# A change to a kernel

A Trainium2 kernel in Tile. Each change is traced through the code before it is run; then its result is given, and at the end why.

## The inputs

From the reference program:

~~~python
D_MODEL = 2048
BATCH = 1
SEQ = 256
DEPTH = 2
S5_WIDTH = D_MODEL
S5_GROUP = 16
S5_GROUPS = S5_WIDTH // S5_GROUP
S5_STATE = 64
S5_DT_MIN = 1e-3
S5_DT_MAX = 1e-1
ATT_HEADS = 16
ATT_HEAD_DIM = D_MODEL // ATT_HEADS
Q_LORA = 512
KV_LORA = 512
IDX_HEADS = 16
IDX_DIM = 128
IDX_TOPK = 256
Q_BLOCK = 128
DSA_IN_WIDTH = Q_LORA + KV_LORA + IDX_DIM + IDX_HEADS
REL_BUCKETS = 32
REL_MAX_DIST = 128
MOE_GROUPS = 4
MOE_PER_GROUP = 8
MOE_EXPERTS = MOE_GROUPS * MOE_PER_GROUP
MOE_TOPK = 2
MOE_FF = 256
DN_ALPHA = (2 * DEPTH) ** 0.25
DN_BETA = (8 * DEPTH) ** -0.25
N_S5_LAYERS = (DEPTH + 1) // 2
N_DSA_LAYERS = DEPTH // 2
LN_EPS = 1e-5
RMS_EPS = 1e-6
kernel_name = "hybrid_s5_dsa_hmoe_deepnorm"
~~~

The reference program's inputs, by name, type and shape:

~~~text
x: float32 [1, 256, 2048]
rel_bias: float32 [32, 16]
s5_w_in: float32 [1, 2048, 2048]
s5_a_re: float32 [1, 128, 64]
s5_a_im: float32 [1, 128, 64]
s5_log_dt: float32 [1, 128]
s5_b_re: float32 [1, 128, 64, 16]
s5_b_im: float32 [1, 128, 64, 16]
s5_c_re: float32 [1, 128, 16, 64]
s5_c_im: float32 [1, 128, 16, 64]
s5_d: float32 [1, 128, 16]
s5_w_glu: float32 [1, 2048, 2048]
s5_w_out: float32 [1, 2048, 2048]
dsa_w_in: float32 [1, 2048, 1168]
dsa_q_norm: float32 [1, 512]
dsa_kv_norm: float32 [1, 512]
dsa_w_uq: float32 [1, 512, 2048]
dsa_w_qidx: float32 [1, 512, 2048]
dsa_w_uk: float32 [1, 16, 128, 512]
dsa_w_uv: float32 [1, 16, 512, 128]
dsa_w_out: float32 [1, 2048, 2048]
moe_w_group: float32 [2, 2048, 4]
moe_b_group: float32 [2, 4]
moe_w_expert: float32 [2, 2048, 32]
moe_b_expert: float32 [2, 32]
moe_w_gate: float32 [2, 32, 2048, 256]
moe_w_up: float32 [2, 32, 2048, 256]
moe_w_down: float32 [2, 32, 256, 2048]
ln_mix_g: float32 [2, 2048]
ln_mix_b: float32 [2, 2048]
ln_ffn_g: float32 [2, 2048]
ln_ffn_b: float32 [2, 2048]
~~~

## The kernel

This version passes the check below. Parts that the changes do not touch are left out, as marked.

~~~python
import itertools
import math
from contextlib import ExitStack
import concourse.bass as bass
import concourse.tile as tile
from concourse import mybir
from concourse.bass import ds
from concourse._compat import with_exitstack
F32 = mybir.dt.float32
F32R = mybir.dt.float32r
BF16 = mybir.dt.bfloat16
I32 = mybir.dt.int32
AF = mybir.ActivationFunctionType
OP = mybir.AluOpType
AX = mybir.AxisListType
D = 2048
L = 256
P = 128
KC = D // P
CB = 512
NBLK = D // CB
# ... lines 22 to 31 left out
RMS_EPS = 1e-6
HEADS = 16
TOPK = 64
NEXP = 32
CAP = 32
WCAP = 64
NQ = NEXP // 4
FF = 256
# ... lines 40 to 45 stand in the diff
    return bass.AP(tensor=ap.tensor, offset=ap.offset + offset, ap=dims)
@with_exitstack
def kernel_body(ctx: ExitStack, tc: tile.TileContext, A, out):
    nc = tc.nc
    V, S, G, T = nc.vector, nc.scalar, nc.gpsimd, nc.tensor
    const = ctx.enter_context(tc.tile_pool(name="const", bufs=1))
    ringp = ctx.enter_context(tc.tile_pool(name="ring", bufs=RING))
    accp = ctx.enter_context(tc.tile_pool(name="accp", bufs=1, reuse_waits="tile"))
    def mm(o, l, r, start, stop):
        T.matmul(o, l, r, start=start, stop=stop)
    def keep_warm(p, n):
        for _ in range(n):
# ... lines 58 to 64 left out
        V.tensor_tensor(dst[1], src, dst[0].bitcast(F32), op=OP.subtract)
# ... lines 66 to 70 left out
            sh = [x.rearrange("p (a b) -> p a b", a=src.shape[1]) for x in t]
        parts(src, sh)
        return t
    def new_acc():
        accs.append(accp.tile([P, 2, D], F32, name="acc", tag="acc"))
    plan = []
    issued = []
    spare, spare_pool, last_spare = set(), [None], {}
# ... lines 79 to 85 stand in the diff
    taken = [0]
    def take():
        t = issued[taken[0]]
        taken[0] += 1
        return t
    def col_block(w, cols, rows_p, rows_c):
        def f(t):
            nc.sync.dma_start(t.rearrange("p (c n) -> p c n", c=KC),
                              dram(w, cols, [[rows_p, P], [rows_c, KC], [1, CB // 2]]))
        return f
    between = []
    def w_in_first(t):
        for k in range(2):
            nc.sync.dma_start(t.rearrange("p (c n) -> p c n", c=KC)[:, 8 * k:8 * k + 8],
                              dram(A["s5_w_in"], k * 8 * D, [[KC * D, P], [D, 8], [1, CB // 2]]))
            while between:
                between.pop(0)()
    def w_in_blk(b):
        return col_block(A["s5_w_in"], b * 256, KC * D, D)
    def w_glu_blk(b):
        return col_block(A["s5_w_glu"], b * 256, D, P * D)
    def out_blk(w, b, h):
        def f(t):
            nc.sync.dma_start(t.rearrange("p (c n) -> p c n", c=8),
                              dram(w, h * 8 * P * D + b * CB, [[D, P], [P * D, 8], [1, CB]]))
        return f
    def plan_s5():
        plan.append(w_in_first)
        plan.append(w_in_blk(1))
        plan.append(w_in_blk(2))
        for b in range(2):
            plan.append(w_glu_blk(b))
        for b in range(3, 8):
            plan.append(w_in_blk(b))
        for b in range(2, 8):
            plan.append(w_glu_blk(b))
        for b in range(4):
            for h in range(2):
                plan.append(out_blk(A["s5_w_out"], b, h))
# ... lines 125 to 131 left out
        G.iota(t, pattern=[[1, P]], base=0, channel_multiplier=-1, allow_small_or_imprecise_dtypes=True)
    iota_diff(ident)
    V.tensor_scalar(ident, ident, 0.0, None, op0=OP.is_equal)
    def bucket_runs():
# ... lines 136 to 142 left out
        for i in range(1, 385):
            if i == 384 or arr[i] != arr[st]:
                runs.append((st, i, arr[st]))
# ... lines 146 to 150 left out
    def bias_rows(relT, arr):
        G.dma_start(relT, dram(A["rel_bias"], 0, [[1, HEADS], [HEADS, 32]]))
# ... lines 153 to 156 left out
    def load_x(dst, between=None, apart=P * D, step=D):
        for h in range(2):
            if h and between:
                between()
            nc.sync.dma_start(dst[:, h], dram(A["x"], h * apart, [[step, P], [1, D]]))
    def transpose_x(src, xT, pool, cs, c0=0):
        for c in cs:
            p = pool.tile([P, 512], F32, name="mm")
            for c2 in range(2):
                for h in range(2):
                    T.transpose(p[:, c2 * 256 + h * 128:c2 * 256 + (h + 1) * 128], src[:, h, c + c2::KC], ident)
            S.activation(xT[:, c - c0:c - c0 + 2, :], p.rearrange("p (a b) -> p a b", a=2), AF.Copy)
    def s5():
        with ExitStack() as ph:
            big = ph.enter_context(tc.tile_pool(name="s5big", bufs=2, reuse_waits="tile"))
# ... lines 172 to 177 left out
            pu = ph.enter_context(tc.tile_pool(name="s5u", bufs=1, space=bass.MemoryType.PSUM, reuse_waits="tile"))
# ... lines 179 to 182 left out
            x = big.tile([P, 2, D], F32, name="x", tag="big")
            nc.sync.dma_start(ldt, dram(A["s5_log_dt"], 0, [[2, 64], [1, 2]]))
            def small_loads():
                nc.sync.dma_start(are, dram(A["s5_a_re"], 0, [[128, 64], [1, 128]]))
                nc.sync.dma_start(aim, dram(A["s5_a_im"], 0, [[128, 64], [1, 128]]))
            load_x(x, small_loads, D, 2 * D)
            braw = [small(f"braw{i}", [64, P, GP]) for i in range(2)]
            def load_b():
                for i, n in enumerate(("s5_b_re", "s5_b_im")):
                    nc.sync.dma_start(braw[i], dram(A[n], 0, [[P * GP, 64], [GP, P], [1, GP]]))
            between.append(load_b)
            issue()
# ... lines 195 to 197 left out
            def st_cr(cb, eng):
                cr[cb] = [crp.tile([P, NST], F32, name=f"cr{i}") for i in range(2)]
                for i, n in enumerate(("s5_c_re", "s5_c_im")):
                    eng.dma_start(cr[cb][i], dram(A[n], cb * P * NST, [[NST, P], [1, NST]]))
            for cb in range(3):
                st_cr(cb, nc.sync)
            for _ in range(RING - 1):
                issue()
# ... lines 206 to 276 left out
            keep_warm(pro.tile([P, 512], F32, name="mm"), W_S5[0])
            dt, _ = expm1_exp("dt", ldt, 2, [])
# ... lines 279 to 286 left out
            def to_phi():
                pt = pro.tile([P, 512], F32, name="mm")
                T.transpose(pt[:, 64:128], phi, ident[0:64, 0:64])
# ... lines 290 to 295 left out
            def st_u(cb, c0=0, c1=KC):
                if c0 == 0:
# ... lines 298 to 301 left out
                for c in range(c0, c1):
                    mm(p[:, 0:L], w[:, c, (cb % 2) * 128:(cb % 2 + 1) * 128], xT[:, c, :], c == 0, c == KC - 1)
                if c1 < KC:
                    return
                if cb % 2 == 1:
                    issue()
                uT[cb] = wk.tile([P, L], F32, name="uT", bufs=5)
                S.activation(uT[cb], p[:, 0:L], AF.Copy)
            xT = big.tile([P, KC, L], F32, name="xT", tag="big")
            def x_tr(k):
                transpose_x(x, xT, pro, (2 * k,))
# ... lines 313 to 324 left out
            def st_pb(i, g):
                for k in range(8 * g, 8 * g + 8):
                    T.transpose(pb[i][:, k, :], braw[i][:, :, k], ident[0:64, 0:64])
# ... lines 328 to 347 left out
            pt = pro.tile([P, 512], F32, name="mm")
            for i, q in enumerate((r, kr, ki, ni, nr)):
                T.transpose(pt[:, i * 64:(i + 1) * 64], q, ident[0:64, 0:64])
# ... lines 351 to 356 left out
            wk = late.enter_context(tc.tile_pool(name="s5w", bufs=2, reuse_waits="tile"))
# ... lines 358 to 366 left out
            G.dma_start(d16, dram(A["s5_d"], 0, [[128, 16], [1, 128]]))
# ... lines 368 to 392 left out
            def st_eb(cb):
                for hh in range(2):
                    h = slice(64 * hh, 64 * hh + 64)
                    G.tensor_copy(ebs[cb % 3][h, :, :, hh, :], E[h, :, :, 4 * cb:4 * cb + 4].rearrange("p s i q k -> p (s i) q k"))
# ... lines 397 to 399 left out
            def st_tr(cb):
                p = ptr.tile([P, 512], F32, name="te")
                for s in range(2):
                    for i in range(2):
                        n = (2 * s + i) * 128
                        T.transpose(p[:, n:n + 128], both(cb, s, i), ident)
                pc = ptc[cb] = ptr.tile([P, 512], F32, name="tc")
                for i in range(2):
                    T.transpose(pc[:, i * 128:(i + 1) * 128], ec[cb][i].rearrange("p a b -> p (a b)"), ident)
# ... lines 409 to 472 left out
            def st_y(cb):
                yp = py.tile([P, 512], F32, name="yp")
                T.matmul(yp[:, 0:C2], k0[cb], uT[cb][:, 0:C2], start=True, stop=False, skip_group_check=True)
                for i in range(4):
                    for s in range(2):
                        for q in range(4):
                            o, m = yp[32 * q:32 * q + 32], prods[cb][i][:, q, :]
                            T.matmul(o[:, C2:L] if s else o[:, 1:C2], ct[cb][:, s, i // 2, 32 * q:32 * q + 32],
                                     m if s else m[:, 0:C2 - 1], start=False, stop=i == 3, skip_group_check=True)
# ... lines 482 to 493 left out
            def st_glu(cb, obs):
# ... lines 495 to 497 left out
                for ob in obs:
                    w = wgl[ob // 2]
                    T.matmul(gl[ob // 2][:, ob % 2, :], w[:, cb, (ob % 2) * 128:(ob % 2 + 1) * 128], zT[:, cb, :],
                             start=(cb == 0 and ob % 2 == 0), stop=cb == KC - 1, skip_group_check=True)
            gx = []
            def st_x(i, c0, c1):
                if c0 == 0:
                    gx.append(((ptr if i else pu).tile([P, 2, L], F32, name="te" if i else "u"),
                               take().rearrange("p (c n) -> p c n", c=KC)))
                for c in range(c0, c1):
                    for k in range(2):
                        T.matmul(gx[i][0][:, k, :], gx[i][1][:, c, k * 128:(k + 1) * 128], zT[:, c, :],
                                 start=c + k == 0, stop=c == KC - 1, skip_group_check=True)
# ... lines 511 to 517 left out
            T.transpose(pt[:, 0:16], d16, ident[0:16, 0:16])
# ... lines 519 to 523 left out
            ptr = gs_.enter_context(tc.tile_pool(name="s5tr", bufs=1, side="right", space=bass.MemoryType.PSUM, reuse_waits="tile"))
# ... lines 525 to 594 left out
            for _ in range(NG // 2 + 2):
                issue()
            sT = [big.tile([P, KC, L], F32R, name="sTr", tag="big")]
            tgs = []
            def st_sig(ob, src):
# ... lines 600 to 610 left out
                tgs.append((ob, tg))
            late.close()
            wk = ph.enter_context(tc.tile_pool(name="s5w2", bufs=1, reuse_waits="tile"))
            spl = ph.enter_context(tc.tile_pool(name="s5sp", bufs=3, reuse_waits="tile"))
            sT.append(wk.tile([P, KC, L], F32R, name="sTl"))
            zr, zl = (wk.tile([P, KC, L], F32R, name=n) for n in ("zr", "zl"))
            ws = {}
            NO = (KC - NG - 4) // 2
            def w_split(i):
                if i >= 8 * NO:
                    return
                if i % 8 == 0:
                    ws["w"] = take()
                ws[i] = split(spl, ws["w"][:, (i % 8) * 512:(i % 8 + 1) * 512])
                if i % 8 == 7:
                    issue()
# ... lines 627 to 635 left out
            for o in range(NO):
                pg = pmm.tile([P, 2, L], F32, name="mm")
                for c in range(0, KC, 2):
                    w_split(8 * o + c // 2 + 2)
                    for i, (a, b) in enumerate(((0, 0), (0, 1), (1, 0))):
                        for c2 in range(2):
                            for k in range(2):
                                n = c2 * 256 + k * 128
                                T.matmul(pg[:, k, :], ws[8 * o + c // 2][a][:, n:n + 128], (zr, zl)[b][:, c + c2, :],
                                         start=c + c2 + k + i == 0, stop=c + c2 == KC - 1 and i == 2, skip_group_check=True)
# ... lines 646 to 648 left out
                if o == NO - 1:
                    todo.append(lambda: st_sig(0, None))
                if o == NO - 2:
                    gs_.close()
                    po = [ph.enter_context(tc.tile_pool(name=f"s5po{i}", bufs=2, side="right", space=bass.MemoryType.PSUM,
                                                        reuse_waits="tile")) for i in range(2)]
            return out_proj(lambda c, h: [t[:, c, h * 128:(h + 1) * 128] for t in sT], po, spl, todo)()
    def out_proj(parts_of, pmm, spl, todo=()):
        stt = lnp.tile([P, 2, NBLK, 6], F32, name="ln_st")
        w, ws, po, rest, at = {}, {}, {}, list(todo), [0]
        N = 16 * NBLK
        def w_split(i):
# ... lines 661 to 664 left out
            ws[i] = split(spl, w[0][:, i % 8])
            if i % 8 == 7:
                issue()
        def evac(b, h):
            bs = slice(b * CB, (b + 1) * CB)
            p = po[b][h]
            rest.append(lambda: V.scalar_tensor_tensor(acc[:, h, bs], acc[:, h, bs], ALPHA, p, op0=OP.mult, op1=OP.add))
            rest.append(lambda: V.bn_stats(stt[:, h, b, :], acc[:, h, bs]))
        def products(i, h):
            b, c = divmod(i, 16)
            for x, y in ((0, 0), (1, 0), (0, 1)):
                mm(po[b][h], parts_of(c, h)[x], ws[i][y], c + x + y == 0, c == KC - 1 and y == 1)
        def go(n=N):
            if not ws:
                w_split(0); w_split(1)
            for i in range(at[0], n):
                b, c = divmod(i, 16)
                if c == 0:
                    po[b] = [pmm[b % 2].tile([P, 512], F32, name="mm") for _ in range(2)]
# ... lines 684 to 701 left out
    def newton_rsqrt(v, n, fill=()):
# ... lines 703 to 706 left out
        for _ in range(3):
# ... lines 708 to 715 left out
    def ln_start(stt):
        stt, gbt = stt
        mv, ve = ln_moments(stt)
        return mv, ve, gbt[:, 0:D], gbt[:, D:2 * D]
# ... lines 720 to 735 left out
    def last_norm(stt):
        with ExitStack() as ph:
            one = ph.enter_context(tc.tile_pool(name="fin", bufs=1, reuse_waits="tile"))
            ps = ph.enter_context(tc.tile_pool(name="finp", bufs=1, space=bass.MemoryType.PSUM, reuse_waits="tile"))
# ... lines 740 to 746 left out
            for _ in range(3):
# ... lines 748 to 751 left out
            N = CB
            cs = [slice(c, c + N) for c in range(0, D, N)]
            row = ident[0:1, 0:1].to_broadcast([1, P])
            po = []
            for k, s in enumerate(cs):
                po.append(ps.tile([P, N], F32, name=f"po{k}"))
# ... lines 758 to 761 left out
            def store(h, s):
                nc.sync.dma_start(dram(out, h * P * D + s.start, [[D, P], [1, N]]), acc[:, h, s])
# ... lines 764 to 783 left out
    def gu_part(n, li, e, half):
        def f(t):
            for i in range(2):
                nc.sync.dma_start(t[:, i * D:(i + 1) * D],
                                  dram(A[n], (li * NEXP + e + i) * D * FF + half * 8 * FF, [[KC * FF, P], [1, 8 * FF]]))
        return f
    def dn_cols(li, e, half):
        def f(t):
            for j in range(2):
                nc.sync.dma_start(t[:, j * D:(j + 1) * D].rearrange("p (j n) -> p j n", j=2),
                                  dram(A["moe_w_down"], (li * NEXP + e + j) * FF * D + half * 1024,
                                       [[2 * D, P], [D, 2], [1, 1024]]))
        return f
    def dn_all(li, e):
        def f(t):
            nc.sync.dma_start(t, dram(A["moe_w_down"], (li * NEXP + e) * FF * D, [[2 * D, P], [1, 2 * D]]))
        return f
    def plan_moe(li):
        todo = []
        for qd in range(NQ):
            if qd == NQ - 1:
                at_gb = len(todo)
                todo.append(lambda t: None)
            for half in range(2):
                for n in ("moe_w_gate", "moe_w_up"):
                    for i in range(2):
                        todo.append(gu_part(n, li, 4 * qd + 2 * i, half))
            if qd < NQ - 1:
                for e in range(4):
                    todo.append(dn_all(li, 4 * qd + e))
            else:
                for half in range(2):
# ... lines 816 to 826 stand in the diff
        with ExitStack() as ph:
            pool = lambda st, n, b, **k: st.enter_context(tc.tile_pool(name=n, bufs=b, reuse_waits="tile", **k))
# ... lines 829 to 835 stand in the diff
            plg = pool(ph, "mlg", 1, **PS)
            def sm(name, shape, dtype=F32):
                return one.tile(shape, dtype, name=name)
            gTc = sm("gTc", [P, 2, KC])
            for i, n in enumerate(("ln_mix_g", "ln_mix_b")):
                nc.sync.dma_start(gTc[:, i], dram(A[n], li * D, [[KC, P], [1, KC]]))
            xT = [prp.tile([P, 4, L], F32, name="xTa")]
            plS = prp.tile([P, L], F32, name="plS")
            wr = prp.tile([P, KC, 64], F32, name="wr")
            wex = prp.tile([P, KC, NEXP], F32, name="wex")
            wge = prp.tile([P, KC, 4], F32, name="wge")
            gbT = prp.tile([P, 2, KC], F32, name="gbT")
            wb = prp.tile([P, KC, 44], F32, name="wb")
            xT.append(prp.tile([P, 4, L], F32, name="xTb"))
            xT += xT
            for i, n in enumerate(("ln_mix_g", "ln_mix_b")):
                G.dma_start(gbT[:, i], dram(A[n], li * D, [[4, P], [CB, NBLK], [1, 4]]))
            G.dma_start(wex.rearrange("p c n -> p (c n)"),
                        dram(A["moe_w_expert"], li * D * NEXP, [[4 * NEXP, P], [CB * NEXP, NBLK], [1, 4 * NEXP]]))
            G.dma_start(wge.rearrange("p c n -> p (c n)"), dram(A["moe_w_group"], li * D * 4, [[4 * 4, P], [CB * 4, NBLK], [1, 4 * 4]]))
            G.memset(wr, 0.0)
            for i, t in ((0, wr), (1, wb)):
                if i:
                    G.memset(wb, 0.0)
                for w, a, n in ((wex, 0, 32), (wge, 40, 4)):
                    G.tensor_tensor(t[:, :, a:a + n], w, gbT[:, i, :, None].to_broadcast([P, KC, n]), op=OP.mult)
            rbias = prp.tile([P, 56], F32, name="rbias")
            G.memset(rbias, PAD)
            G.dma_start(rbias[:, 0:32], dram(A["moe_b_expert"], li * 32, [[0, P], [1, 32]]))
            G.dma_start(rbias[:, 40:44], dram(A["moe_b_group"], li * 4, [[0, P], [1, 4]]))
            gs56 = prp.tile([P, 56], F32, name="gs56")
            G.memset(gs56, 0.0)
            ones = prp.tile([P, 1], F32, name="ones")
            G.memset(ones, 1.0)
            sel = prp.tile([P, 56], F32, name="sel")
            G.tensor_tensor(sel, ident[:, 0:56], ident[:, 64:120], op=OP.add)
            sw = prp.tile([P, 8, 2, 44], F32, name="sw")
# ... lines 873 to 876 left out
            gbr = sm("gbr", [8, 2, 256], F32R); gbl = sm("gbl", [8, 2, 256], F32R)
            id8 = sm("id8", [8, 8], F32R)
            slot1 = sm("slot1", [P, WCAP])
            G.iota(slot1, pattern=[[1, WCAP]], base=1, channel_multiplier=0, allow_small_or_imprecise_dtypes=True)
            slotp = sm("slotp", [P, 1])
            for j in range(4):
                G.iota(slotp[CAP * j:CAP * j + CAP], pattern=[[1, 1]], base=1, channel_multiplier=1,
                       allow_small_or_imprecise_dtypes=True)
            identb = sm("identb", [P, P], BF16)
            G.tensor_copy(identb, ident)
            trib = sm("trib", [P, P], BF16)
            G.memset(trib, 1.0)
            G.affine_select(trib, trib, pattern=[[1, P]], compare_op=OP.is_gt, fill=0.0, base=0, channel_multiplier=-1)
            oneb = sm("oneb", [P, P], BF16)
            G.memset(oneb, 1.0)
            lg = sm("lg", [P, 2, 56])
            el, gl = lg[:, :, 0:40], lg[:, :, 40:56]
            rp = sm("rp", [P, 2, 2, 8]); gr8 = sm("gr8", [P, 2, 8])
            for t in (rp, gr8):
                G.memset(t, PAD)
            G.tensor_copy(id8, ident[0:8, 0:8])
            xz = one.tile([P, 2, D], F32, name="xz")
            pl = plg.tile([P, 2, 256], F32, name="pl")
            pjk = pool(pre, "mjk", 2, side="right", **PS)
            junk, plT = (pjk.tile([P, 512], F32, name="junk") for _ in range(2))
            def logits(b):
                for c in range(4 * b, 4 * b + 4):
                    o = 64 * (c % 2)
                    T.matmul(plT[o:o + 64, 0:L], wr[:, c, :], xT[b][:, c % 4, :], start=c < 2, stop=c >= KC - 2,
                             skip_group_check=True)
            mv, ve = ln_moments(stt)
            for b in range(NBLK):
                for c in range(0, 4, 2):
                    p = pmm.tile([P, 512], F32, name="mm")
                    for c2 in range(2):
                        for h in range(2):
                            T.transpose(p[:, c2 * 256 + h * 128:c2 * 256 + (h + 1) * 128],
                                        acc[:, h, b * CB + c + c2:(b + 1) * CB:4], ident)
                    S.activation(xT[b][:, c:c + 2, :], p.rearrange("p (a b) -> p a b", a=2), AF.Copy)
# ... lines 916 to 918 left out
            nm = sm("nm", [P, 2])
# ... lines 920 to 923 left out
            nr = sm("nr", [P, 2])
            V.tensor_tensor(nr, nm, rs, op=OP.mult)
            logits(NBLK - 1)
            def st_z(q, h):
                o = xz[:, h].rearrange("p (c k) -> p c k", c=KC)[:, 4 * q:4 * q + 4]
# ... lines 929 to 935 left out
            S.activation(plS, plT[:, 0:L], AF.Copy)
            for h in range(2):
                mm(pl[:, h, 0:56], plS[:, h * 128:(h + 1) * 128], sel, True, True)
# ... lines 939 to 943 left out
            em8 = sm("em8", [P, 2, 8])
# ... lines 945 to 949 left out
            go = sm("go", [P, 2, 16])
            for h in range(2):
                V.match_replace(go[:, h], gr8[:, h], gl[:, h], 3e38)
            pen = sm("pen", [P, 2, 4])
# ... lines 954 to 959 left out
            er = sm("er", [P, 2, 2, 40])
            for h in range(2):
                V.match_replace(er[:, h, 1], rp[:, h, 1], el[:, h], 3e38)
            m1 = sm("m1", [P, 2, 32]); am = sm("am", [P, 2, 32]); ab = sm("ab", [P, 2, 32], BF16)
            V.tensor_tensor(ab, er[:, :, 1, 0:32], el[:, :, 0:32], op=OP.not_equal)
            V.tensor_tensor(am, er[:, :, 1, 0:32], el[:, :, 0:32], op=OP.not_equal)
            p = pmm.tile([P, 512], F32, name="mm")
# ... lines 967 to 971 left out
            mf = sm("mf", [1, 1]); mi = sm("mi", [1, 1], I32)
            pos = sm("pos", [P, 2, 32])
            V.scalar_tensor_tensor(pos, p[:, 0:64].rearrange("p (a b) -> p a b", a=2), 1.0, am, op0=OP.add, op1=OP.mult)
            keep_warm(junk, 0)
            pt = pl.rearrange("p a b -> p (a b)")
            mm(pt[0:32, 0:128], ab[:, 0], trib, True, True)
            mm(pt[0:32, 128:256], ab[:, 1], trib, True, False)
# ... lines 979 to 986 stand in the diff
                V.tensor_scalar(ngm, gr8[:, :, 0], -1.0, None, op0=OP.mult)
                V.tensor_tensor(dd, em8[:, :, 1], em8[:, :, 0], op=OP.subtract)
                for h in range(2):
                    S.activation(eg[:, h], gl[:, h, 0:4], AF.Exp, bias=ngm[:, h:h + 1], accum_out=gs[:, h:h + 1])
                S.activation(dd, dd, AF.Exp)
                V.tensor_copy(rp[:, :, 0, 0:1], em8[:, :, 0:1])
                for h in range(2):
                    V.match_replace(er[:, h, 0], rp[:, h, 0], el[:, h], 3e38)
                V.tensor_tensor(m1, er[:, :, 0, 0:32], el[:, :, 0:32], op=OP.not_equal)
                V.tensor_scalar(w1, dd, 1.0, None, op0=OP.add)
                V.tensor_tensor(m2, am, m1, op=OP.subtract)
                V.tensor_tensor(w1, w1, gs, op=OP.mult)
                V.reciprocal(w1, w1)
                V.tensor_tensor(w2, w1, dd, op=OP.mult)
                for h in range(2):
                    V.tensor_scalar(m2[:, h], m2[:, h], w2[:, h:h + 1], None, op0=OP.mult)
                for h in range(2):
                    V.scalar_tensor_tensor(gt[:, h], m1[:, h], w1[:, h:h + 1], m2[:, h], op0=OP.mult, op1=OP.add)
                V.tensor_copy(g4[:, :, 0], gt)
                V.tensor_tensor(g4[:, :, 1], gt, g4[:, :, 0].bitcast(F32), op=OP.subtract)
            warm = sm("warm", [P, 1])
            pre.close()
            wk = pool(ph, "mow", 2)
# ... lines 1010 to 1023 stand in the diff
                    for h in range(2):
                        mm(p[:, c * P:(c + 1) * P], xz[:, h, (4 * q + c) * P:(4 * q + c + 1) * P],
                           ohr[:, h].rearrange("p a b -> p (a b)").bitcast(F32), h == 0, h == 1)
                for c in range(4):
                    k = 4 * q + c
                    g, b = gTc[:, 0, k:k + 1], gTc[:, 1, k:k + 1]
                    if first and c % 2:
                        V.tensor_scalar(xs[:, k], p[:, c * P:(c + 1) * P], g, b, op0=OP.mult, op1=OP.add)
                    else:
                        S.activation(xs[:, k], p[:, c * P:(c + 1) * P], AF.Identity, scale=g, bias=b)
            def gslots(ohr, gcols, n):
                p = pmm.tile([P, 512], F32, name="mm")
                i = 0
                for h in range(2):
                    for rl in range(2):
                        mm(p[:, 0:n], ohr[:, h].rearrange("p a b -> p (a b)"), gcols[:, h, rl], i == 0, i == 3)
                        i += 1
                g = wk.tile([P, 1], F32, name="gsl")
                w = P // n
                for e in range(n):
                    V.tensor_copy(g[w * e:w * e + w], p[w * e:w * e + w, e:e + 1])
                return g
# ... lines 1046 to 1054 stand in the diff
                    T.transpose(p[:, j * 128:(j + 1) * 128], hh[:, j::2], ident)
                hT = wk.tile([P, 2, P], F32, name="hT")
                S.activation(hT, p[:, 0:256].rearrange("p (a b) -> p a b", a=2), AF.Copy)
                return hT
            def gb_parts(g, b, f):
                t = wk.tile([P, CB], F32, name="yr", tag="yr")[0:8].rearrange("p (i n) -> p i n", i=2)
                for i, n in enumerate((g, b)):
                    G.dma_start(t[:, i], dram(A[n], li * D, [[256, 8], [1, 256]]))
# ... lines 1063 to 1066 left out
                p = pmm.tile([P, 512], F32, name="mm")
                for j in range(2):
                    for src in (gbr, gbl):
                        mm(p[:, j * 256:(j + 1) * 256], id8[:, 2 * b + j:2 * b + j + 1].to_broadcast([8, P]), src[:, i],
                           src is gbr, src is gbl)
                return p
            def residual(k):
                b, i = divmod(k, 2)
                p = spread_blk(b, i)
                for h in range(2):
                    a = acc[:, h, b * CB:(b + 1) * CB]
# ... lines 1078 to 1084 stand in the diff
                        V.tensor_tensor(a, a, t, op=OP.add)
            def spread(t, i):
                for b in range(NBLK):
# ... lines 1088 to 1094 stand in the diff
                yd = pyd.tile([P, 512], F32, name="yd")
                for j in range(2):
                    for e in range(4):
                        mm(yd[CAP * e:CAP * e + CAP, :], hT[:, j, CAP * e:CAP * e + CAP],
                           w(e, j, b), j == 0, j == 1)
                return y_parts(yd)
            def spread_out(ps, y, sc, h, start=True, stop=True):
                for i in range(2):
                    mm(ps, sc[:, h * 128:(h + 1) * 128], y[i], start and i == 0, stop and i == 1)
            def scatter(y, sc, b, h, first=False):
                ps = psc.tile([P, 512], F32, name="ps")
                spread_out(ps, y, sc, h)
                bs = slice(b * CB, (b + 1) * CB)
                if first:
                    V.tensor_copy(acc[:, h, bs], ps)
                else:
                    V.tensor_tensor(acc[:, h, bs], acc[:, h, bs], ps, op=OP.add)
            ohs, xss, gsl, scs, hTs = {}, {}, {}, {}, {}
            ohs[0] = onehot(pos[:, :, 0:4], 4)
# ... lines 1114 to 1119 stand in the diff
                ohs[qd] = onehot(pos[:, :, 4 * qd:4 * qd + 4], 4)
                xss[qd] = xs_tile()
            def st_small(qd):
                p = pmm.tile([P, 512], F32, name="mm")
                for e in range(4):
                    mm(p[CAP * e:CAP * e + CAP, 0:L], identb[0:NEXP, 4 * qd + e:4 * qd + e + 1].to_broadcast([NEXP, CAP]), posT,
                       True, True)
                scs[qd] = wk.tile([P, L], F32R, name="sc")
                V.tensor_scalar(scs[qd], p[:, 0:L], slotp, None, op0=OP.is_equal)
                gsl[qd] = gslots(ohs[qd], g4[:, :, :, 4 * qd:4 * qd + 4], 4)
            def gate_up(qd, half, during=None):
                for k in range(2):
                    w = [take().rearrange("p (e c f) -> p e c f", e=2, c=8) for _ in range(2)]
                    for c in range(8):
                        for e in range(4):
                            es = slice(CAP * e, CAP * e + CAP)
                            T.matmul(gu[es, k * FF:(k + 1) * FF], xss[qd][:, 8 * half + c, es], w[e // 2][:, e % 2, c, :],
# ... lines 1137 to 1143 stand in the diff
                    y, qd, b = pend[0]
                    for h in halves:
                        scatter(y, scs[qd], b, h, first=qd == 0)
                    if halves[-1]:
                        pend.clear()
            def st_down(qd):
                last = qd == NQ - 1
                n = 2 if last else 4
                for b in range(NBLK):
                    if b % n == 0:
                        at = taken[0]
                        if last:
                            t = [take().rearrange("p (e j n) -> p e j n", e=2, j=2) for _ in range(2)]
                            w = lambda e, j, b, t=t: t[e // 2][:, e % 2, j, b % 2 * CB:(b % 2 + 1) * CB]
                        else:
                            t = [take().rearrange("p (j n) -> p j n", j=2) for _ in range(4)]
                            w = lambda e, j, b, t=t: t[e][:, j, b * CB:(b + 1) * CB]
                    y = down(hTs[qd], w, b)
                    if b % n == n - 1:
                        for i in range(len(t)):
                            if at + i not in last_spare[li]:
                                issue()
                    settle()
                    if last and b:
                        st_stats(b - 1)
                    pend.append((y, qd, b))
            def st_stats(b):
                for h in range(2):
                    V.bn_stats(stt[:, h, b, :], acc[:, h, b * CB:(b + 1) * CB])
# ... lines 1173 to 1187 stand in the diff
                                T.transpose(p[:, h * 128:(h + 1) * 128],
                                            ohr[:, h, 0:2].rearrange("p a b -> p (a b)").bitcast(F32), ident)
# ... lines 1190 to 1218 stand in the diff
                            V.tensor_copy(curt[:, :, 0, 0:30], cur[:, :, 2:32])
                            V.tensor_copy(cur[:, :, 0:30], curt[:, :, 0, 0:30])
                            V.tensor_copy(curt[:, :, :, 0:30], curg[:, :, :, 2:32].bitcast(F32))
                            V.tensor_copy(curg[:, :, :, 0:30], curt[:, :, :, 0:30])
            xss[0] = xs_tile()
            gu = pgu.tile([P, 512], F32, name="gu")
            for q in range(2):
                gather(ohs[0], q, xss[0], True)
# ... lines 1227 to 1231 left out
            for qd in range(NQ):
# ... lines 1233 to 1239 left out
                else:
                    gu = pgu.tile([P, 512], F32, name="gu")
# ... lines 1242 to 1249 left out
                hh = act_part(gu, gsl[qd])
                if qd == 1:
                    hTs[qd] = h_trans(hh)
# ... lines 1253 to 1259 left out
                if qd != 1:
                    hTs[qd] = h_trans(hh)
# ... lines 1262 to 1267 left out
    def plan_dsa():
        for c0 in range(0, KC, 3):
            n = min(3, KC - c0)
            def f(t, c0=c0, n=n):
                nc.sync.dma_start(t[:, 0:n * 1168], dram(A["dsa_w_in"], c0 * 1168, [[KC * 1168, P], [1, n * 1168]]))
            plan.append(f)
        def colhalf(w, hf):
            def f(t):
                nc.sync.dma_start(t.rearrange("p (j n) -> p j n", j=4), dram(w, hf * 1024, [[4 * D, P], [D, 4], [1, 1024]]))
            return f
        def heads(w, hf):
            def f(t):
                nc.sync.dma_start(t.rearrange("p (h n) -> p h n", h=8),
                                  dram(A[w], hf * 8 * P * 512, [[512, P], [P * 512, 8], [1, 512]]))
            return f
        for n in ("dsa_w_qidx", "dsa_w_uq"):
            for hf in range(2):
                plan.append(colhalf(A[n], hf))
        for n in ("dsa_w_uv", "dsa_w_uk"):
            for hf in range(2):
                plan.append(heads(n, hf))
        for b in range(4):
            for h in range(2):
                plan.append(out_blk(A["dsa_w_out"], b, h))
    def dsa(stt):
        att = 128.0 ** -0.5
        spans = ((0, 0, 128), (1, 128, 384))
        with ExitStack() as ph:
# ... lines 1296 to 1299 left out
            prp = pool(pre, "dpre", 1, side="right")
# ... lines 1301 to 1303 left out
            cc = prp.tile([P, 2, 2, 512], F32, name="cc")
            gain = prp.tile([P, 2, 512], F32, name="gain")
# ... lines 1306 to 1310 left out
            for i, n in enumerate(("dsa_q_norm", "dsa_kv_norm")):
                G.dma_start(gain[:, i], dram(A[n], 0, [[0, P], [1, 512]]))
            xT = [dxp.tile([P, KC, L], F32R, name=n) for n in ("xTr", "xTl")]
# ... lines 1314 to 1320 left out
            def w_split(c):
# ... lines 1322 to 1327 left out
                ws[c] = [prs.tile([P, 1168], F32R, name=n, bufs=3) for n in ("spr", "spl")]
                S.activation(ws[c][0], src, AF.Copy)
                (G if c < 2 else V).tensor_tensor(ws[c][1], src, ws[c][0].bitcast(F32), op=OP.subtract)
            def proj(c):
                for i in range(3):
                    a, b = CUTS[i], CUTS[i + 1]
                    for x, y in ((0, 0), (1, 0), (0, 1)):
                        for h in range(2):
                            mm(pp[i][h][:, 0:b - a], xT[x][:, c, h * 128:(h + 1) * 128], ws[c][y][:, a:b],
                               c + x + y == 0, c == KC - 1 and y == 1)
                if c % 3 == 2 or c == KC - 1:
                    issue()
            def x_parts(q):
                for c in range(4 * q, 4 * q + 4, 2):
                    p = ptr.tile([P, 512], F32, name="tr")
                    for c2 in range(2):
                        for h in range(2):
                            T.transpose(p[:, c2 * 256 + h * 128:c2 * 256 + (h + 1) * 128], acc[:, h, c + c2::KC], ident)
                    parts(p, [t[:, c:c + 2, :].rearrange("p a b -> p (a b)") for t in xT])
            ws = {}
            w_split(0); w_split(1)
            keep_warm(ptr.tile([P, 512], F32, name="tr"), 30)
            centre, shift, _ = layer_norm(stt)
# ... lines 1351 to 1353 left out
            for c in range(KC):
# ... lines 1355 to 1364 left out
                if c == 9:
                    issue()
            prl.close()
            ss = one.tile([P, 2, 4], F32, name="ss")
            junk = prp.tile([P, 390], F32, name="junk")
# ... lines 1370 to 1405 left out
            def up_l(i):
                V.tensor_tensor(upw(i)[1], upc[i], upw(i)[0].bitcast(F32), op=OP.subtract)
                if i % 8 == 7:
                    issue()
# ... lines 1410 to 1421 left out
            def st_ct(i):
                for j in range(0, 4, 2):
                    p = ptr.tile([P, 512], F32, name="tr")
                    for j2 in range(2):
                        for h in range(2):
                            T.transpose(p[:, j2 * 256 + h * 128:j2 * 256 + (h + 1) * 128], cc[:, h, i, j + j2::4], ident)
# ... lines 1428 to 1450 left out
                p = pmm.tile([P, 512], F32, name="mm")
# ... lines 1452 to 1460 left out
            for hd in range(HEADS + 1):
                if hd < HEADS:
                    p = up(hd)
                    if hd == 0:
# ... lines 1465 to 1468 left out
                        for h in range(2):
                            T.transpose(pk[:, h * 128:(h + 1) * 128], ki[:, h, 0:128], ident)
# ... lines 1471 to 1499 left out
            def topk(h, a, b, n):
                for _ in range(n):
# ... lines 1502 to 1504 left out
            def v_split(i):
# ... lines 1506 to 1511 left out
                if i % 8 == 7:
                    issue()
# ... lines 1514 to 1524 left out
            for o in range(4):
                p2 = [(pmm, poo)[o % 2].tile([P, 512], F32, name="mm") for _ in range(2)]
# ... lines 1527 to 1550 left out
            def st_uk(hd):
# ... lines 1552 to 1554 left out
                for j in range(4):
                    T.transpose(p[:, j * 128:(j + 1) * 128], wu[0][:, hd % 8, j::4], ident)
                if hd % 8 == 7:
                    issue()
# ... lines 1559 to 1565 left out
                p = pmm.tile([P, 512], F32, name="mm")
# ... lines 1567 to 1580 left out
            def st_exp(hd, lm, nm):
                sm = wk.tile([P, 2], F32, name="sm", bufs=3)
                pe[hd] = wk.tile([P, 384], F32, name="pe", bufs=3)
                for h, a, b in spans:
                    S.activation(pe[hd][:, a:b], lm[:, a:b], AF.Exp, bias=nm[:, h:h + 1], accum_out=sm[:, h:h + 1])
                return sm
            def st_norm(hd, sm):
                V.reciprocal(sm, sm)
                for h, a, b in spans:
                    V.tensor_scalar(pe[hd][:, a:b], pe[hd][:, a:b], sm[:, h:h + 1], None, op0=OP.mult)
            def st_pt(hd):
                p = poo.tile([P, 512], F32, name="mm")
                for i in range(3):
                    T.transpose(p[:, i * 128:(i + 1) * 128], pe[hd][:, i * 128:(i + 1) * 128], ident)
# ... lines 1595 to 1597 left out
                po = poo.tile([P, 512], F32, name="mm")
# ... lines 1599 to 1648 left out
_INS = ["x", "rel_bias", "s5_w_in", "s5_a_re", "s5_a_im", "s5_log_dt", "s5_b_re", "s5_b_im", "s5_c_re", "s5_c_im",
        "s5_d", "s5_w_glu", "s5_w_out", "dsa_w_in", "dsa_q_norm", "dsa_kv_norm", "dsa_w_uq", "dsa_w_qidx",
        "dsa_w_uk", "dsa_w_uv", "dsa_w_out", "moe_w_group", "moe_b_group", "moe_w_expert", "moe_b_expert",
        "moe_w_gate", "moe_w_up", "moe_w_down", "ln_mix_g", "ln_mix_b", "ln_ffn_g", "ln_ffn_b"]
_OUTS = [((1, 256, 2048), "float32")]
def kernel(**inputs):
# ... lines 1655 to 1666 left out
    for i, (shape, dtype) in enumerate(_OUTS):
        dt = _mybir.dt.from_np(_np.dtype(dtype))
        outs.append(nc.dram_tensor(f"out_{i}_dram", shape, dt, kind="ExternalOutput").ap())
# ... lines 1670 to 1674 left out
~~~

## The check

Each version is built for the chip and then run in the instruction-level simulator with its race detector on. The run must end, and the outputs must be finite and agree with the reference within bounds. A version can fail by a data race, a semaphore race, a deadlock, NaN or inf, wrong values, a read of memory that it has not written, or a refusal by the build. The simulator fills memory that was never written with NaN and refuses most reads of bytes that still belong to an earlier tile. Tile gives a tile its slot at its first write; tiles of one tag take their slots in the order in which the code first writes them, while other ready work may be reordered; a deadlock over slots is found when the kernel is built. The race detector takes semaphore waits and drains, with what follows from them, as order. Queue order serves between TensorE's matmuls and transposes, except in the row-tile case below; on another engine it does not order a compute instruction's write after an earlier compute instruction's read, whatever the distance. It also counts as data races, when nothing orders them, two engines on one PSUM bank and 32-partition quadrant, reads included; two matmuls from different row tiles of one tiling mode into one bank and quadrant; and two Pool instructions in which different Q7 cores both read or both write the same 16 partitions, the cores being counted from each operand's start partition. A wait on an engine's compute instruction covers its earlier compute instructions. Most reads of SBUF or PSUM bytes last written under another tensor's name are refused, padding included.

## Change 1, to the kernel above

~~~diff
--- before.py
+++ after.py
@@ -40,6 +40,7 @@
 NEG = -1.0e30
 PAD = -3.0e38
 RING = 6
+SPARE = 3
 W_END = 10
 W_S5 = (24,)
 def dram(ap, offset, dims):
@@ -79,7 +80,7 @@
     def issue():
         i = len(issued)
         if i < len(plan):
-            t = (spare_pool[0].tile([P, 4096], F32, name="ring", tag="ring", bufs=2) if i in spare else
+            t = (spare_pool[0].tile([P, 4096], F32, name="ring", tag="ring", bufs=SPARE) if i in spare else
                  ringp.tile([P, 4096], F32, name="ring", tag="ring"))
             plan[i](t)
             issued.append(t)
@@ -816,11 +817,11 @@
                     for i in range(2):
                         todo.append(dn_cols(li, 4 * qd + 2 * i, half))
         last_spare[li] = []
-        for i in (RING, RING + 1):
+        for i in range(RING, RING + SPARE):
             while i < len(todo):
                 spare.add(len(plan) + i)
                 k = i
-                i += RING + 2 - (i > at_gb)
+                i += RING + SPARE - (i > at_gb)
             last_spare[li].append(len(plan) + k)
         plan.extend(todo)
     def moe(li, stt):
@@ -829,7 +830,8 @@
             PS = dict(space=bass.MemoryType.PSUM)
             one = pool(ph, "mo1", 1)
             spare_pool[0] = one
-            issue(); issue()
+            for _ in range(SPARE):
+                issue()
             pre = ExitStack()
             prp = pool(pre, "mopre", 1, side="right")
             pmm = pool(ph, "mmm", 2, **PS)
@@ -979,8 +981,8 @@
             mm(pt[0:32, 128:256], ab[:, 0], oneb, False, True)
             mm(pt[0:32, 256:384], ab[:, 0], identb, True, True)
             mm(pt[0:32, 384:512], ab[:, 1], identb, True, True)
-            aT = sm("aT", [32, L], BF16); posT = sm("posT", [32, L], BF16)
-            ngm = sm("ngm", [P, 2]); gs = sm("gs", [P, 2]); eg = sm("eg", [P, 2, 4]); gp = sm("gp", [P, 2])
+            posT = sm("posT", [32, L], BF16)
+            ngm = sm("ngm", [P, 2]); gs = sm("gs", [P, 2]); eg = sm("eg", [P, 2, 4])
             dd = sm("dd", [P, 2]); w1 = sm("w1", [P, 2]); w2 = sm("w2", [P, 2])
             m2 = sm("m2", [P, 2, 32]); gt = sm("gt", [P, 2, 32]); g4 = sm("g4", [P, 2, 2, 32], F32R)
             def st_gates():
@@ -1010,14 +1012,14 @@
             pgu = pool(ph, "mgu", 1, **PS)
             pyd = pool(ph, "myd", 2, **PS)
             psc = pool(ph, "msc", 2, **PS)
-            def onehot(pcols, n, name="ohr", cap=CAP, **k):
-                ohr = wk.tile([P, 2, n, cap], F32R, name=name, **k)
+            def onehot(pcols, n, cap=CAP):
+                ohr = wk.tile([P, 2, n, cap], F32R, name="ohr", bufs=1)
                 for h in range(2):
                     V.tensor_tensor(ohr[:, h, 0:n], slot1[:, None, 0:cap].to_broadcast([P, n, cap]),
                                     pcols[:, h, :, None].to_broadcast([P, n, cap]), op=OP.is_equal)
                 return ohr
             def xs_tile():
-                return wk.tile([P, KC, P], F32, name="xs")
+                return wk.tile([P, KC, P], F32, name="xs", bufs=1)
             def gather(ohr, q, xs, first=False):
                 p = pmm.tile([P, 512], F32, name="mm")
                 for c in range(4):
@@ -1046,9 +1048,8 @@
             def act_part(gu, g):
                 sg = wk.tile([P, FF], F32, name="sg", bufs=1)
                 S.activation(sg, gu[:, 0:FF], AF.Silu)
-                hh = wk.tile([P, FF], F32, name="hh", bufs=1)
-                V.scalar_tensor_tensor(hh, gu[:, FF:2 * FF], g, sg, op0=OP.mult, op1=OP.mult)
-                return hh
+                V.scalar_tensor_tensor(sg, gu[:, FF:2 * FF], g, sg, op0=OP.mult, op1=OP.mult)
+                return sg
             def h_trans(hh):
                 p = pmm.tile([P, 512], F32, name="mm")
                 for j in range(2):
@@ -1078,7 +1079,7 @@
                     if i:
                         V.tensor_tensor(a, a, p, op=OP.add)
                     else:
-                        t = wk.tile([P, CB], F32, name="yl", tag="yl")
+                        t = wk.tile([P, CB], F32, name="yl", tag="yl", bufs=1)
                         V.tensor_tensor(t.rearrange("p (k c) -> p k c", c=KC),
                                         xz[:, h].rearrange("p (c k) -> p k c", c=KC)[:, 32 * b:32 * b + 32, :],
                                         p.rearrange("p (k c) -> p k c", c=KC), op=OP.mult)
@@ -1088,7 +1089,7 @@
                     p = spread_blk(b, i)
                     S.activation(t[:, i * D + b * CB:i * D + (b + 1) * CB], p, AF.Copy)
             def y_parts(yd):
-                y = [wk.tile([P, CB], F32R, name=n) for n in ("yr", "yl")]
+                y = [wk.tile([P, CB], F32R, name=n, bufs=b) for n, b in (("yr", 2), ("yl", 1))]
                 parts(yd, y)
                 return y
             def down(hT, w, b):
@@ -1114,6 +1115,7 @@
             V.tensor_reduce(mf, p[0:1, 64:96], axis=AX.X, op=OP.max)
             V.tensor_copy(mi, mf)
             st_z(2, 0); st_z(3, 0)
+            aT = wk.tile([32, L], BF16, name="aT", tag="sg", bufs=1)
             V.tensor_copy(aT, pt[0:32, 256:512])
             V.scalar_tensor_tensor(posT, pt[0:32, 0:256], 1.0, aT, op0=OP.add, op1=OP.mult)
             def st_oh(qd):
@@ -1137,7 +1139,9 @@
                                      start=half + c + k == 0, stop=half == 1 and c == 7, skip_group_check=True)
                         if during and k == 0:
                             during(8 * half + c)
-                    issue(); issue()
+                    for i in (2, 1):
+                        if taken[0] - i not in last_spare[li]:
+                            issue()
             pend = []
             def settle(halves=range(2)):
                 if pend:
@@ -1173,15 +1177,14 @@
             def past_cap():
                 rv = nc.values_load(mi[0:1, 0:1], min_val=0, max_val=L)
                 with tc.If(rv > CAP):
-                    cur = sm("cur", [P, 2, 32]); curg = sm("curg", [P, 2, 2, 32], F32R); curt = er[:, :, :, 0:32]
-                    posw = sm("posw", [P, 2, 32])
+                    cur, posw = m1, m2; curg = sm("curg", [P, 2, 2, 32], F32R); curt = er[:, :, :, 0:32]
                     V.tensor_scalar(posw, pos, float(WCAP - CAP), None, op0=OP.add)
                     with tc.For_i(0, -(-(L - CAP) // WCAP), 1):
                         V.tensor_scalar(posw, posw, float(WCAP), None, op0=OP.subtract)
                         V.tensor_copy(cur, posw)
                         V.tensor_copy(curg, g4.bitcast(F32))
                         with tc.For_i(0, NEXP // 2, 1) as ip:
-                            ohr = onehot(cur[:, :, 0:2], 2, "ohw", WCAP, bufs=1)
+                            ohr = onehot(cur[:, :, 0:2], 2, WCAP)
                             g = gslots(ohr, curg[:, :, :, 0:2], 2)
                             p = pmm.tile([P, 512], F32, name="mm")
                             for h in range(2):
@@ -1190,29 +1193,26 @@
                             sc = wk.tile([P, L], F32R, name="scw", bufs=1)
                             V.tensor_copy(sc, p[:, 0:L])
                             gw = plg.tile([P, 2, 256], F32, name="pl")
-                            xs, ws = xs_tile(), xs_tile()
-                            ws = ws.rearrange("p a b -> p (a b)").rearrange("p (i n f) -> p i n f", i=2, f=FF)
+                            xs = xs_tile()
                             for q in range(4):
                                 gather(ohr, q, xs)
-                                for n in range(2):
-                                    for e in range(2):
-                                        w = ws[:, e]
-                                        G.dma_start(w, A[("moe_w_gate", "moe_w_up")[n]][li].rearrange(
-                                            "(i e) (p c) f -> i e p c f", e=2, c=KC)[ds(ip, 1), e][:, :, 4 * q:4 * q + 4]
-                                            .rearrange("a p c f -> p (a c) f"))
-                                        for c in range(4):
-                                            T.matmul(gw[64 * e:64 * e + 64, n], xs[:, 4 * q + c, 64 * e:64 * e + 64], w[:, c, :],
-                                                     start=q + c + n == 0, stop=q == 3 and c == 3, skip_group_check=True)
+                                for n, e, c0 in itertools.product(range(2), range(2), range(0, 4, 2)):
+                                    w = wk.tile([P, 2, FF], F32, name="yr", tag="yr")
+                                    G.dma_start(w, A[("moe_w_gate", "moe_w_up")[n]][li].rearrange(
+                                        "(i e) (p c) f -> i e p c f", e=2, c=KC)[ds(ip, 1), e][:, :, 4 * q + c0:4 * q + c0 + 2]
+                                        .rearrange("a p c f -> p (a c) f"))
+                                    for c in range(2):
+                                        T.matmul(gw[64 * e:64 * e + 64, n], xs[:, 4 * q + c0 + c, 64 * e:64 * e + 64], w[:, c, :],
+                                                 start=q + c0 + c + n == 0, stop=q == 3 and c0 + c == 3, skip_group_check=True)
                             hT = h_trans(act_part(gw.rearrange("p a b -> p (a b)"), g))
                             for b in range(NBLK):
                                 yd = pyd.tile([P, 512], F32, name="yd")
-                                for e in range(2):
-                                    w = ws[:, e].rearrange("p n f -> p (n f)").rearrange("p (j n) -> p j n", j=2)
+                                for e, j in itertools.product(range(2), range(2)):
+                                    w = wk.tile([P, CB], F32, name="yr", tag="yr")
                                     G.dma_start(w, A["moe_w_down"][li].rearrange(
-                                        "(i e) (p j) n -> i e p j n", e=2, j=2)[ds(ip, 1), e][:, :, :, b * CB:(b + 1) * CB]
-                                        .rearrange("a p j n -> p (a j) n"))
-                                    for j in range(2):
-                                        mm(yd[64 * e:64 * e + 64, :], hT[:, j, 64 * e:64 * e + 64], w[:, j], j == 0, j == 1)
+                                        "(i e) (p j) n -> i e p j n", e=2, j=2)[ds(ip, 1), e][:, :, j:j + 1, b * CB:(b + 1) * CB]
+                                        .rearrange("a p j n -> p (a j n)"))
+                                    mm(yd[64 * e:64 * e + 64, :], hT[:, j, 64 * e:64 * e + 64], w, j == 0, j == 1)
                                 y = y_parts(yd)
                                 for h in range(2):
                                     scatter(y, sc, b, h)
~~~

### Trace

1. The hunks in order.
 - `SPARE = 3`: spare "ring" tiles of 16384 bytes in pool `mo1` go from 2 to 3.
 - `plan_moe`: spare indices start at 6, 7, 8 with step 9.
 - `moe` entry: three `issue()`.
 - `aT` leaves `mo1` for `wk` under tag "sg"; `gp` goes.
 - `onehot` and `xs_tile`: one buffer each, name "ohw" merged into "ohr".
 - `act_part`: in-place product in `sg`.
 - "yl": one buffer; "yr" keeps two.
 - `gate_up`: the two `issue()` become conditional.
 - `past_cap`: `cur, posw = m1, m2`; weights come through "yr" tiles instead of a second xs tile.

2. Ring plan. Quads 0 to 6 add 12 entries each, so `at_gb` = 84; the last quad adds 1 + 8 + 4, making 97. Start 6 gives 6, 15, ..., 78, 87, then +8 to 95, then 103. Start 7 ends 79, 88, 96. Start 8 ends 80, 89, then 97, which is outside. `last_spare` holds 95, 96, 89. Does the order of frees match? With nine outstanding, take j issues j + 9 up to 83, giving 92. Entry 84 stays held. Then 85 gives 93 (ring), 86 gives 94 (ring), 87 gives 95 (spare), 88 gives 96 (spare), and 89 issues nothing. 90 gives 97, a ring tile of the next plan. Each spare issue follows the use of a spare. Three skips bring nine outstanding back to six.

3. Can the skip in `gate_up` test the wrong index? After two takes, `taken[0] - 2` and `taken[0] - 1` are exactly the two just used. Index 89 lies in 85..92, the last quad's gate/up parts, so the new test is needed, and it fires once. 95 and 96 fall to `st_down`, with its unchanged test `at + i not in last_spare[li]`. Both sides use absolute plan indices. Closed.

4. Space in `mo1` and `wk`. Change: +16384; xs -8192, ohr -1024, ohw -1024, hh -1024, yl -2048, aT -512, cur and posw -512, gp one 32-byte slot. Net is near +2016, but the peak matters. Ring 98304, acc 16384, spares 49152, xz 16384 come to 180224. The printed `wk` tags give 8192 + 1024 + 1024 + 2048 + 4096 + 2048 + 2048 + 1024 + 64 = 21568. The printed small `mo1` tiles come to about 10112 with `curg`. `mopre`, from its printed tiles, is 4096 + 1024 + 4096 + 2048 + 256 + 128 + 2816 + 4096 + 224 + 224 + 32 + 224 + 2816 = 22080.

5. Against 208 KiB = 212992, which the Trainium skill's SBUF page gives as approximate usable space, the `wk` phase is 180224 + 10112 + 21568 = 211904, leaving 1088 before `ident` (512) and `ln_st` (192). The `mopre` phase without `curg` is also 211904; with `curg` it is 212416, leaving 576, which `ident` and `ln_st` (704) exceed by 128. Whether `curg` counts while `mopre` lives is builder behaviour not printed, and small tiles lie in left-out lines. The fit is very tight and stays open as a risk, not as a shown fault.

6. `aT` in tag "sg": 256 bf16 is 512 bytes in a 1024-byte slot. It is written by `V.tensor_copy(aT, ...)` and last read in the next line for `posT`. The first `sg` write in `act_part` comes later in the code and waits for that release. Every byte read was written under the name `aT`. Closed.

7. `act_part` in place: `in1` and the output are the same access pattern, element for element, with `gu` the only PSUM tensor input. The output is in SBUF. `h_trans` then reads `sg` with all 256 columns written. The next quad's `sg` waits for those transposes, which appear earlier in the loop. Closed.

8. "yl" with one buffer. `st_down` writes y(b) before `settle()` scatters y(b-1). Is this a cycle? The yl(b) subtract waits for the scatter matmuls of b-1. Those read y(b-1) and `scs` and write a `psc` tile; none depends on yl(b), and `yd` has two banks. The scatter matmuls are on TensorE, the waiting subtract is on VectorE and `psc` has two buffers, so it does not hold them back. "yr" still has two. No cycle follows.

9. xs with one buffer. If a gather for qd + 1 stands inside `gate_up(qd)` through `during`, its evacuation waits for the last gate/up matmuls of qd. Those need only `gu`, the ring tiles and xs(qd), not a `pmm` tile. For "ohr", one cycle would be a gather of qd + 1 taking a `pmm` tile before `gslots` of qd. The order of `st_oh` and `st_small` in the loop is left out. `st_small` directly uses `ohs[qd]` and the printed lines show no inversion.

10. `past_cap` names. `m1` and `m2` are [P, 2, 32] F32, like the old `cur` and `posw`. Their last printed reads are in `st_gates`, which also makes `g4`, read here; dependencies on the tiles hold the order. `ohr` at WCAP is 2·2·64·4 = 1024 bytes, equal to 2·4·32·4.

11. Gate/up loop in `past_cap`. Each `w` is [P, 2, FF], 2048 bytes, matching the DMA of columns `4*q + c0` to +2. First trip n=0, e=0, c0=0, c=0: start on partitions 0-63. With e=1, start on 64-127. At n=1 there is no start, so columns 256-511 overwrite on clear bits, as the Trainium skill's PSUM page states. Last trip q=3, c0=2, c=1 stops at channel 15. All 16 channels are covered once.

12. Down loop: for each e, j=0 starts and j=1 stops, on separate quadrants per e. The source `[:, :, j:j+1, ...]` merged as `(a j n)` has a and j of size 1, so 512 contiguous elements match `[P, CB]`. The old `(a j)` already merged a size-1 a of unlike stride. Four weight tiles and then the y tile rotate through two "yr" slots; each earlier one is read by its matmul before the next but one needs its slot. `yl` is free after both scatters.

13. Weighing. No certain fault appears. The riskiest new access is the yl(b) write with y(b-1) pending, closed by the scatter in `settle()` depending on nothing of b. What remains is the tight sum of step 5 and the unseen order of step 9. The forecast is a pass, with a space refusal or slot deadlock as the alternatives.

Verdict before the run: it passes the check (chance of passing: 68 in 100).

### Result

The version was refused by the build.

~~~text
ValueError: Not enough space for pool "mopre" with 21.5625 kb per partition, max_allocated=0 in MemoryType.SB. There was 21.15625 kb per partition left
  Pool allocated at kernel.py:829
  line 1671, in kernel: kernel_body(tc, args, outs[0])
~~~

## Trying a fix

Pool "mopre" asks for 21.5625 kb, 22080 bytes, exactly the sum of its printed tiles. Only 21.15625 kb, 21664 bytes, remains, so 416 bytes are missing. The third spare "ring" tile that `SPARE = 3` puts in `mo1` takes 16384 bytes. The savings in `wk` do not help here, because `wk` opens after `pre.close()`. Step 5 left this total open. A repair must free 416 bytes among pools alive with `mopre`. `plS` takes 1024 there, and is written from `plT` only after all printed `logits` reads of `xT[0]`. Placing it in `xT[0]` keeps the third spare and costs `wk`, whose printed 21568 bytes fit in 21664, nothing.

~~~diff
--- before.py
+++ after.py
@@ -843,5 +843,5 @@
                 nc.sync.dma_start(gTc[:, i], dram(A[n], li * D, [[KC, P], [1, KC]]))
             xT = [prp.tile([P, 4, L], F32, name="xTa")]
-            plS = prp.tile([P, L], F32, name="plS")
+            plS = xT[0][:, 0]
             wr = prp.tile([P, KC, 64], F32, name="wr")
             wex = prp.tile([P, KC, NEXP], F32, name="wex")
~~~

`mopre` falls to 21056 bytes, 608 below the space left. The copy into `plS` waits for the last `plT` matmul, which follows all printed reads of `xT[0]`, so no router operand is overwritten early. A left-out later reader of `xT[0]` is unlikely. `wk` has only 96 bytes to spare by its printed tags, so a left-out tag of more than 96 bytes would be refused next. The unseen loop order for "ohr" and "xs" could still give a slot deadlock. Chance of passing: 76 in 100.

The patched version passed the check.

The pass confirms that 1024 bytes fewer in `mopre` are enough and that `wk` fits; the patched version was not run on a chip. The patch cures the fault for the check and keeps all of change 1. `plS` follows the `plT` products anyway, so no printed overlap is given up. That nothing reads `xT[0]` later was a guess at left-out lines. Moving `curg` from `mo1` to `wk`, with `bufs=1` because `wk` gives two buffers by default, is another place by the totals, untested.

## Why change 1 failed

The message supplies the deciding rule: a pool must fit whole beside the pools still open. Before the change, `mo1` was smaller by 15328 bytes (16384 for the spare, less 1056 for `aT`, `cur`, `posw` and `gp`), so `mopre` had 36992 bytes free. That margin protected it. The 13312 bytes saved in `wk` lower only the later phase.

On a chip. The build refuses this version, so no program exists and nothing reaches a chip.

The trace in hindsight. Step 5 went wrong in its weighing. It reached "`ident` and `ln_st` (704) exceed by 128" and left that as a risk, and step 13 forecast a pass. It allowed that `curg` might not count while `mopre` lives.

Printed code argued against that. `curg` comes from `sm`, hence from `mo1`, a pool that stays open throughout. With the printed tiles counted whole, 180224 + 10112 + 704 leaves 21952 of 212992, already below 22080. The remainder in the message is 288 lower again, if 212992 is the limit, which likely reflects small left-out tiles.

The "Net is near +2016" of step 4 is right for the `wk` phase; the `mopre` phase bears +15328. The slot order left open in step 9 is no second fault: the patched version keeps those lines and passed.

To carry over. When a change pays for a larger long-lived pool with savings in a pool opened later, total each phase separately, counting every tile of an open pool, including those requested inside a conditional. When the printed tiles alone pass the limit, forecast the refusal.
